# A change to a kernel

A Trainium2 kernel in raw Bass. Each change is traced through the code before it is run; then its result is given, and at the end why.

## The inputs

From the reference program:

~~~python
D_MODEL = 1024
BATCH = 1
SEQ = 1024
DEPTH = 2
GLA_HEADS = 4
GLA_DV = D_MODEL // 8
GLA_DK = GLA_DV // 2
GLA_LOWRANK = 16
GLA_TAU = 16.0
GLA_CHUNK = 64
DIFF_HEADS = 4
DIFF_DV = D_MODEL // 8
DIFF_DQK = DIFF_DV // 2
Q_BLOCK = 128
REL_BUCKETS = 32
REL_MAX_DIST = 128
MIX_WIDTH = GLA_HEADS * GLA_DV + DIFF_HEADS * DIFF_DV
D_FF = -(-8 * D_MODEL // (3 * 256)) * 256
RMS_EPS = 1e-6
IN_SIZES = [
    GLA_HEADS * GLA_DK,
    GLA_HEADS * GLA_DK,
    GLA_HEADS * GLA_DV,
    GLA_HEADS * GLA_DV,
    GLA_LOWRANK,
    DIFF_HEADS * 2 * DIFF_DQK,
    DIFF_HEADS * 2 * DIFF_DQK,
    DIFF_HEADS * DIFF_DV,
]
IN_WIDTH = sum(IN_SIZES)
IN_SPLITS = [int(s) for s in np.cumsum(IN_SIZES)[:-1]]
kernel_name = "hymba_gla_diffattn_t5bias_sandwich_adaln"
_drawn_inputs = setup_inputs
def setup_inputs(seed: int = 0) -> dict:
    key = jax.random.key(seed)
    ks = jax.random.split(key, 16)
    f32 = jnp.float32
    nrm = lambda k, shape, s: jax.random.normal(k, shape, f32) * s
    return {
        "x": nrm(ks[0], (BATCH, SEQ, D_MODEL), 1.0),
        "c": nrm(ks[1], (BATCH, D_MODEL), 1.0),
        "w_mod": nrm(ks[2], (DEPTH, D_MODEL, 6 * D_MODEL), 0.5 * D_MODEL ** -0.5),
        "b_mod": nrm(ks[3], (DEPTH, 6 * D_MODEL), 0.02),
        "norm_gains": 1.0 + nrm(ks[4], (DEPTH, 4, D_MODEL), 0.05),
        "w_in": nrm(ks[5], (DEPTH, D_MODEL, IN_WIDTH), D_MODEL ** -0.5),
        "w_gla_gate": nrm(ks[6], (DEPTH, GLA_LOWRANK, GLA_HEADS * GLA_DK), GLA_LOWRANK ** -0.5),
        "b_gla_gate": nrm(ks[7], (DEPTH, GLA_HEADS * GLA_DK), 0.1),
        "gla_norm": 1.0 + nrm(ks[8], (DEPTH, GLA_DV), 0.05),
        "diff_lambda": nrm(ks[9], (DEPTH, 4, DIFF_DQK), 0.1),
        "diff_norm": 1.0 + nrm(ks[10], (DEPTH, DIFF_DV), 0.05),
        "rel_bias": nrm(ks[11], (REL_BUCKETS, DIFF_HEADS), 0.5),
        "w_out": nrm(ks[12], (DEPTH, MIX_WIDTH, D_MODEL), MIX_WIDTH ** -0.5),
        "w_gate_up": nrm(ks[13], (DEPTH, D_MODEL, 2 * D_FF), D_MODEL ** -0.5),
        "w_down": nrm(ks[14], (DEPTH, D_FF, D_MODEL), D_FF ** -0.5),
    }
def setup_inputs(seed=0):
    import zlib
    import numpy as np
    out = dict(_drawn_inputs(seed))
    spreads = {}
    factors = {'b_gla_gate': 3.736, 'gla_norm': 4.142, 'diff_lambda': 4.811, 'diff_norm': 3.144}
    for name, (base, spread) in spreads.items():
        noise = np.random.default_rng([zlib.crc32(name.encode()), seed]).standard_normal(out[name].shape)
        drawn = base * np.exp(spread * noise) if base else spread * noise
        out[name] = __import__('jax').numpy.asarray(drawn.astype(out[name].dtype))
    for name, factor in factors.items():
        out[name] = (out[name] * factor).astype(out[name].dtype)
    return out
~~~

## The kernel

This version passes the check below. Parts that the changes do not touch are left out, as marked.

~~~python
import math
import numpy as np
import concourse.bass as bass
from concourse import mybir
from contextlib import ExitStack
F32 = mybir.dt.float32
F32R = mybir.dt.float32r
ACT = mybir.ActivationFunctionType
ALU = mybir.AluOpType
AX = mybir.AxisListType
D = 1024
S = 1024
L = 2
P = 128
KT = D // P
NT = S // P
HALF = 512
LOW = 16
DK = 64
DV = 128
CH = 64
HEADS = 4
# ... lines 23 to 32 left out
N_COL = N_GV + 4
N_OUT = N_COL + 16
N_FF = N_OUT + KT
N_DOWN = N_FF + 2 * JT
GROUPS = ((0, 1, 2), (3, 4, 5), (6, 7))
# ... lines 38 to 44 left out
RAW_USES = [sum(raw_of(s) == r for s in range(DSTEPS)) for r in range(3)]
P_A, P_B, P_G = 0, 8, 16
P_GN, P_DN, P_LAM, P_BG, NPAR = 48, 49, 50, 51, 53
R_BM, R_GAIN, R_REST, NKEPT = 0, MODS, MODS + 4 * KT, MODS + 4 * KT + 5
MOD1 = 2 * KT
MOD2 = MODS - MOD1
MRING = 4
ACCS = MODS // KT
# ... lines 53 to 62 stand in the diff
        sum(p) for p in STEPS[h][:b]) + (STEPS[h][b][0] if part else 0)
def halves_ended(h, b):
    a = steps_before(h, b, 0)
    return range(a // 8, (a + sum(STEPS[h][b])) // 8)
Y_PAIR = ((0, 1, 2, 3, 0, 1, 0, 1), (0, 1, 2, 3, 0, 1, 2, 3))
T_PAIR = ((2, 2, 2, 0, 1, 0, 2, 3), (2, 2, 3, 2, 3, 2, 3, 2))
T_AFTER = ((2, 2, 2, 4, 5, 4, 6, 7), (2, 2, 3, 2, 3, 2, 3, 2))
VK = 4
C_ID, C_MASK, C_LAM = 0, P, 2 * P
# ... lines 72 to 84 left out
    for at in range(3 * P - 1):
# ... lines 86 to 95 left out
def build(nc, x, c, w_mod, b_mod, gains, w_in, w_gate, b_gate, gla_norm, lam_w, diff_norm,
          rel_bias, w_out, w_gu, w_down, consts, onehot, skew, gates, out):
    ctx = ExitStack()
    with ctx:
        floor = -(-nc.sbuf_base // 32) * 32
        where = {"top": floor}
        def sb(name, shape, dt=F32, over=None, skip=0):
            if over is None:
                at = where[name] = where["top"]
                where["top"] += -(-math.prod(shape[1:]) // 8) * 32
            else:
                at = where[over] + 4 * skip
            return nc.alloc_sbuf_tensor_at(name, shape, dt, offset=at)
        def sem(name):
            return ctx.enter_context(nc.semaphore(name))
        hT = sb("hT", [P, 2, KT, S], F32R)
        wsp = sb("wsp", [P, 2, 2, SLOT], F32R)
        raw = sb("raw", [P, 2, SLOT])
        F = sb("F", [P, JT * S])
# ... lines 115 to 118 left out
        cur = sb("cur", [P, NPAR])
        gaT = sb("gaT", [LOW, 2, S], F32R)
        asp = sb("asp", [P, 2 * S], F32R, over="gaT")
        vtmp = sb("vtmp", [P, S], over="gaT")
# ... lines 123 to 130 left out
        ps = ctx.enter_context(nc.psum_tensor("ps", [P, 8, 512], F32))
        ident = cst[:, C_ID:C_ID + P]
        gmask = cst[:, C_MASK:C_MASK + P]
        Fq, Fgv, Fsr, Fgq, Fgk, Flg = 0, 8192, 12288, 16384, 18432, 20480
        Fk, Fv = (4096, 6144), (5120, 7168)
        Fp, Fat = 16384, 20480
# ... lines 137 to 161 left out
        def aslot(g, k, z):
            w = P * len(GROUPS[g])
            at = (2 * (k % 2) + z) * 3 * P if g < 2 else (2 * (k % 4) + z) * 2 * P
# ... lines 165 to 220 left out
        s_gv, s_gr = sem("s_gv"), sem("s_gr")
        s_fh, s_fe = sem("s_fh"), sem("s_fe")
        s_vt, s_ve, s_sr = sem("s_vt"), sem("s_ve"), sem("s_sr")
        s_gz = sem("s_gz")
        s_gs0 = sem("s_gs0")
        s_gsc, s_gD, s_gE, s_gC = sem("s_gsc"), sem("s_gD"), sem("s_gE"), sem("s_gC")
# ... lines 227 to 233 stand in the diff
        s_ex, s_rc, s_co, s_ad = sem("s_ex"), sem("s_rc"), sem("s_co"), sem("s_ad")
        s_at, s_ate, s_pv = sem("s_at"), sem("s_ate"), sem("s_pv")
        s_asq, s_ams, s_ars, s_on = sem("s_asq"), sem("s_ams"), sem("s_ars"), sem("s_on")
# ... lines 237 to 256 left out
        def own_share(m):
            if m < 3 or m > 14:
                return range(0)
            at = 0 if m == 3 else 2 + 3 * (m - 4) if m < 12 else 26 + 2 * (m - 12)
# ... lines 261 to 263 left out
        def evacuated(l, f, hf=1):
            return l * 24 + (f + 1 if f < NT else NT + 2 * (f - NT) + hf + 1)
# ... lines 266 to 275 left out
        def wait_y(eng, l, c, t):
            if c == 0 and t == 2:
                eng.wait_ge(s_pe, l * SLOTS + N_OUT + KT + CREDIT)
            elif c == 0:
                eng.wait_ge(s_y, l * 12 + (t + 1 if t < 2 else t))
            elif t in (2, 5, 7):
                eng.wait_ge(s_pe, l * SLOTS + N_DOWN + JT * (t // 3 + 1) + CREDIT)
            else:
                eng.wait_ge(s_y, l * 12 + 7 + t - t // 3 + 1)
# ... lines 285 to 291 stand in the diff
        @block.sync
        def _(sp):
            sp.dma_start(cst[:], consts).then_inc(s_cst, 16)
            at = 0
            for src in (gains.rearrange("l i (k p) -> (l i k) p", p=P), gla_norm, diff_norm,
                        b_gate.rearrange("l (k p) -> (l k) p", p=P),
                        c.rearrange("b (k p) -> (b k) p", p=P)):
                n = src.shape[0]
                sp.dma_start(rows_in[at:at + n, 0:P], src).then_inc(s_small, 16)
                at += n
# ... lines 302 to 320 left out
            for l in range(0, L):
                def load(g, r, dst, src):
                    sp.wait_ge(s_lo, g + 1)
                    apart(sp)
                    sp.dma_start(dst, src).then_inc(s_raw[r], 16)
# ... lines 326 to 386 left out
        def _(pool):
            def load_x(src, pairs):
                for i in pairs:
                    apart(pool)
                    pool.dma_start(F[:, 2048 * i:2048 * i + 2048].rearrange("p (t d) -> p t d", t=2),
                                   src[:, 2 * i:2 * i + 2, :]).then_inc(s_xl[i], 16)
# ... lines 393 to 409 left out
            def fetch(l, c, t):
# ... lines 411 to 414 left out
                src = xi if l == 0 and c == 0 else xv
                pool.dma_start(xt[t % 3], src[:, t, :]).then_inc(s_xr[t % 3], 16)
# ... lines 417 to 419 left out
            for l in range(0, L):
# ... lines 421 to 425 left out
                src = bass.AP(tensor=skew.tensor, offset=skew.offset + P - 1,
# ... lines 427 to 493 left out
        def _(act):
            def hi(l, n, np_=P, w=SLOT):
# ... lines 496 to 498 left out
                nc.scalar.activation(wsp[0:np_, r, 0, 0:w], raw[0:np_, r, 0:w],
                                     ACT.Copy).then_inc(s_hi, 1)
            def hi_ff(l, i, q):
# ... lines 502 to 505 left out
                nc.scalar.activation(wsp[:, r, 0, :], raw[:, r, :], ACT.Copy).then_inc(s_hi, 1)
            def pair(r):
                return ps[:, 2 * r:2 * r + 2, :].rearrange("p a b -> p (a b)")
# ... lines 509 to 512 left out
            for l in range(0, L):
# ... lines 514 to 538 left out
                def norm_hi(c, t):
# ... lines 540 to 543 left out
                    if c:
                        to = to.rearrange("p (a b) n -> p a b n", b=2)
                        src = as_k(vt[c][t % 2], c)
                    else:
                        src = kn(vt[c][t % 2])
                    nc.scalar.activation(to, src, ACT.Copy).then_inc(s_hh, 1)
# ... lines 550 to 563 left out
                def hT_hi(c0, t):
# ... lines 565 to 579 left out
                    nc.scalar.activation(hT[:, 0, :, t * P:t * P + P],
                                         F[:, Fv4 + D * (t % 4):Fv4 + D * (t % 4) + D]
                                         .rearrange("p (k n) -> p k n", k=KT),
                                         ACT.Copy).then_inc(s_hh, 1)
# ... lines 584 to 587 left out
                nc.scalar.activation(gaT[:, 0, :], pair(0)[0:LOW], ACT.Copy).then_inc(s_gah, 1)
                for n, dst in ((N_GK0, Fgk), (N_WG, None), (N_GK1, Fgk + S), (N_GQ0, Fgq),
# ... lines 590 to 592 left out
                    if dst is not None:
                        b = {N_GK0: 1, N_GK1: 0, N_GQ0: 1, N_GQ1: 0}[n]
                        nc.scalar.activation(F[:, dst:dst + S], pair(b), ACT.Copy).then_inc(s_tev, 1)
# ... lines 596 to 624 left out
                def column_scale(f):
                    return DK ** -0.5 if COLUMNS[f][0] == "q" else 1.0
                def column_out(f):
# ... lines 628 to 630 left out
                    nc.scalar.activation(column_to(f, 0, S), pair(f % 2), ACT.Copy,
                                         scale=column_scale(f)).then_inc(s_fe, 1)
                def half_out(f, hf):
# ... lines 634 to 642 stand in the diff
                    act.wait_ge(s_fe, evacuated(l, h))
                    o = F[:, Fsr + S * h:Fsr + S * h + S]
                    nc.scalar.activation(o, o, ACT.Silu).then_inc(s_gr, 1)
                def gla_square(t):
                    act.wait_ge(s_gO, l * NT + t + 1)
                    nc.scalar.activation(Wsq, ps[:, 7, :], ACT.Square).then_inc(s_gsq, 1)
# ... lines 649 to 658 left out
                gate_silu(2)
                gate_silu(3)
# ... lines 661 to 676 stand in the diff
                    seen = groups_before(b - 1) if b >= 1 else groups_before(NT - 1) - groups_before(NT)
                    act.wait_ge(s_at, 1 + g0 + (seen if b or h else 0))
                    act.wait_ge(s_mx, u0 + u + 1)
                    at = Fp + 2048 * (b % 2) + 1024 * m
                    nc.scalar.activation(F[:, at:at + n], pair(1 + m)[:, 0:n], ACT.Exp,
                                         bias=ast[:, A_NM + u:A_NM + u + 1],
                                         accum_out=ast[:, A_R + u:A_R + u + 1]
                                         ).then_inc(s_ex, 1)
                def hi_out(k):
# ... lines 686 to 692 stand in the diff
                        act.wait_ge(s_ol, 1 + l * 8 + HEADS)
# ... lines 694 to 738 stand in the diff
                    act.wait_ge(s_asq, 1 + b0 + b)
                    nc.scalar.activation(Wj, ps[:, 7, 0:DV], ACT.Square,
                                         accum_out=Wf[0][:, h * NT + b:h * NT + b + 1]
                                         ).then_inc(s_asq, 1)
                    nc.scalar.activation(F[:, Fq + h * S + b * DV:Fq + h * S + b * DV + DV],
                                         ps[:, 7, 0:DV], ACT.Copy).then_inc(s_on, 1)
                exps(0, 0, 0)
                exps(0, 0, 1)
# ... lines 747 to 760 stand in the diff
                y_square(0, 2, s_xss, y0(0) + 1)
                x_square(0, 1, s_yss, y0(2) + 1)
# ... lines 763 to 793 left out
                def hi_down(s):
# ... lines 795 to 797 left out
                    nc.scalar.activation(wdown(s, 0), raw_down(s, 4, 2), ACT.Copy).then_inc(s_hi, 1)
                def hi_act(s):
# ... lines 800 to 805 left out
                    nc.scalar.activation(aslot(g, k, 0), acts[:, k, c0:c0 + P * len(GROUPS[g])],
                                         ACT.Copy).then_inc(s_ah, 1)
                for i in range(0, JT // 2):
                    for jj in range(2):
# ... lines 810 to 818 left out
                        nc.scalar.activation(W[:, 1024 + 1024 * jj:2048 + 1024 * jj],
                                             pair(2 * jj), ACT.Silu).then_inc(s_f1, 1)
# ... lines 821 to 869 left out
        def _(dve):
            v = nc.vector
            def pair(r):
                return ps[:, 2 * r:2 * r + 2, :].rearrange("p a b -> p (a b)")
# ... lines 874 to 940 left out
            for l in range(0, L):
# ... lines 942 to 1011 left out
                def gla_gates(t):
                    at = l * NT + t
# ... lines 1014 to 1020 left out
                    dve.wait_ge(s_gsc, at + 1)
                    dve.wait_ge(s_gE, 1 + at)
# ... lines 1023 to 1029 left out
                    dve.wait_ge(s_gE, 1 + at + 1)
# ... lines 1031 to 1038 left out
                    v.tensor_tensor(a2(Wkd), k, a2(We[2]), ALU.mult).then_inc(s_gC, 1)
# ... lines 1040 to 1046 left out
                def gla_tile(t):
                    at = l * NT + t
                    dve.wait_ge(s_gA, at + 1)
                    v.tensor_copy(Wkn, ps[:, 4, 0:256])
                    v.tensor_tensor(Wam.rearrange("p (h n) -> p h n", h=HEADS),
                                    ps[:, 5, :].rearrange("p (h n) -> p h n", h=HEADS),
                                    gmask.unsqueeze(1).to_broadcast([P, HEADS, P]),
                                    ALU.mult).then_inc(s_gd, 1)
                    dve.wait_ge(s_gU, at + 1)
                    for e in range(2):
                        for p in range(2):
                            src, dst = Ws[2 * (t % 2) + e], Ws[(2 * (t % 2) + e + 1) % 4]
# ... lines 1059 to 1062 left out
                        last.then_inc(s_gS, 1)
                        dve.wait_ge(s_gS, at * 2 + (e + 1))
                    if t + 1 < NT:
                        gla_gates(t + 1)
                    dve.wait_ge(s_gsq, at + 1)
                    v.tensor_reduce(st[:, S_GSS:S_GSS + 4], Wsq.rearrange("p (h n) -> p h n", h=4),
                                    AX.X, ALU.add).then_inc(s_gss, 1)
                    dve.wait_ge(s_gss, at + 1)
                    v.tensor_scalar(st[:, S_GMS:S_GMS + 4], st[:, S_GSS:S_GSS + 4], 1.0 / DV, EPS,
                                    ALU.mult, ALU.add).then_inc(s_gms, 1)
                    lo_sums(N_COL + t + 2)
                    dve.wait_ge(s_grs, at + 1)
                    o = F[:, Fgv + 512 * t:Fgv + 512 * t + 512]
                    v.tensor_tensor(o.rearrange("p (h n) -> p h n", h=HEADS),
                                    ps[:, 7, :].rearrange("p (h n) -> p h n", h=HEADS),
                                    st[:, S_GRS:S_GRS + HEADS].unsqueeze(2)
                                    .to_broadcast([P, HEADS, DV]), ALU.mult).then_inc(s_gG, 1)
# ... lines 1080 to 1082 left out
                for t in range(NT):
# ... lines 1084 to 1087 left out
                    v.tensor_copy(F[:, Fgv + 512 * t:Fgv + 512 * t + 512], ps[:, t, :]
                                  ).then_inc(s_gv, 1)
                lo_sums(N_GV + 5)
                for t in range(NT):
# ... lines 1092 to 1116 stand in the diff
                    at, n = l * 64 + h * 16 + 2 * b + m, (b + 1) * P
                    w = min(n, NEAR)
                    dve.wait_ge(s_qk, 1 + at + 1)
                    near = pair(1 + m)[:, n - w:n]
                    o = h * NEAR + NEAR - w
                    v.tensor_tensor(near, near, bias[:, o:o + w], ALU.add).then_inc(s_ba, 1)
                    dve.wait_ge(s_ba, at + 1)
                    v.tensor_reduce(ast[:, A_NM + 2 * b + m:A_NM + 2 * b + m + 1],
                                    pair(1 + m)[:, 0:n], AX.X, ALU.max, negate=True
                                    ).then_inc(s_mx, 1)
                def combine(h, b):
# ... lines 1128 to 1134 left out
                    v.tensor_scalar(ast[:, A_CO + b:A_CO + b + 1], ast[:, A_R + i:A_R + i + 1],
                                    ast[:, A_RI + i + 1:A_RI + i + 2], cur[:, P_LAM:P_LAM + 1],
                                    ALU.mult, ALU.mult).then_inc(s_co, 1)
# ... lines 1138 to 1140 left out
                    v.scalar_tensor_tensor(p0, p1, ast[:, A_CO + b:A_CO + b + 1], p0,
                                           ALU.mult, ALU.add).then_inc(s_ad, 1)
                def head_mean(h):
                    a = slice(NT * h, NT * h + NT)
                    at = (l * HEADS + h) * 4
                    dve.wait_ge(s_on, 1 + l * 32 + 8 * h + 8)
                    dve.wait_ge(s_ad, l * 32 + 8 * h + 8)
                    v.reciprocal(Wf[2][:, a], Wf[1][:, a]).then_inc(s_fin, 1)
                    dve.wait_ge(s_fin, at + 1)
                    v.tensor_tensor(Wf[3][:, a], Wf[0][:, a], Wf[2][:, a], ALU.mult).then_inc(s_fin, 1)
                    dve.wait_ge(s_fin, at + 2)
                    v.tensor_tensor(Wf[3][:, a], Wf[3][:, a], Wf[2][:, a], ALU.mult).then_inc(s_fin, 1)
                    dve.wait_ge(s_fin, at + 3)
                    v.tensor_scalar(Wf[4][:, a], Wf[3][:, a], 1.0 / DV, EPS, ALU.mult, ALU.add
                                    ).then_inc(s_ams, 1)
                def head_scale(h):
                    a = slice(NT * h, NT * h + NT)
                    dve.wait_ge(s_ars, l * HEADS + h + 1)
                    v.tensor_tensor(Wf[3][:, a], Wf[5][:, a], Wf[2][:, a], ALU.mult).then_inc(s_fin, 1)
                    dve.wait_ge(s_fin, (l * HEADS + h) * 4 + 4)
                    o = F[:, Fq + S * h:Fq + S * h + S].rearrange("p (b n) -> p b n", b=NT)
                    v.tensor_tensor(o, o, Wf[3][:, a].unsqueeze(2).to_broadcast([P, NT, DV]),
                                    ALU.mult).then_inc(s_ov, 1)
                def lo_out(k):
                    n = N_OUT + k
                    dve.wait_ge(s_hi, l * SLOTS + n + 1)
                    v.tensor_tensor(wres(k, 1), raw[:, n % 2, :], wres(k, 0).bitcast(F32),
                                    ALU.subtract).then_inc(s_lo, 1)
                def head(h):
                    for b in range(NT):
                        combine(h, b)
                        if h == 0 and b == 7:
                            gated(2)
                        for m in range(2):
                            if b < NT - 1:
                                maxes(h, b + 1, m)
# ... lines 1177 to 1186 stand in the diff
                        for i in halves_ended(h, b):
                            f = NT + i // 2
# ... lines 1189 to 1214 stand in the diff
                    j = yj(l, c, t)
                    dve.wait_ge(s_yss, j + 1)
                    v.tensor_scalar(st[:, S_MS + 8 + t:S_MS + 9 + t], st[:, S_SS + 8 + t:S_SS + 9 + t],
                                    1.0 / D, EPS, ALU.mult, ALU.add).then_inc(s_yms, 1)
                def y_mul(c, t):
# ... lines 1220 to 1223 left out
                    v.scalar_tensor_tensor(tmp[c][t % 2], as8(c, t, pair(Y_PAIR[c][t])),
                                           st[:, S_RS + 8 + t:S_RS + 9 + t], as8(c, t, gb),
                                           ALU.mult, ALU.mult).then_inc(s_yu, 1)
# ... lines 1227 to 1232 left out
                def x_mean(c, t):
                    j = yj(l, c, t)
                    dve.wait_ge(s_xss, j + 1)
                    v.tensor_scalar(st[:, S_MS + 16 + t:S_MS + 17 + t],
                                    st[:, S_SS + 16 + t:S_SS + 17 + t],
                                    1.0 / D, EPS, ALU.mult, ALU.add).then_inc(s_xms, 1)
                def x_scale(c, t):
# ... lines 1240 to 1242 left out
                    src = xt[t % 3].rearrange("p (a n) -> p a n", a=4) if c else xt[t % 3]
                    v.tensor_scalar(xn[c][t % 2], src, st[:, S_RS + 16 + t:S_RS + 17 + t], None,
                                    ALU.mult).then_inc(s_xn, 1)
                def norm_v(c, t):
# ... lines 1247 to 1251 left out
                    src = pair(T_PAIR[1 - c][t])
# ... lines 1253 to 1257 left out
                def norm_lo(c, t):
                    dve.wait_ge(s_hh, nj(l, c, t) + 1)
                    to, top = hT[:, 1, :, t * P:t * P + P], hT[:, 0, :, t * P:t * P + P].bitcast(F32)
                    if c:
                        to = to.rearrange("p (a b) n -> p a b n", b=2)
                        top = top.rearrange("p (a b) n -> p a b n", b=2)
                        src = as_k(vt[c][t % 2], c)
                    else:
                        src = kn(vt[c][t % 2])
                    v.tensor_tensor(to, src, top, ALU.subtract).then_inc(s_hl, 1)
# ... lines 1268 to 1273 left out
                y_mean(0, 2)
                y_sum(0, 1)
                y_mul(0, 2)
# ... lines 1277 to 1283 stand in the diff
                norm_v(0, 0)
                x_scale(0, 2)
                y_mean(0, 3)
# ... lines 1287 to 1337 left out
                for j in range(JT):
# ... lines 1339 to 1353 left out
                    v.tensor_tensor(F[:, j * 1024:j * 1024 + 1024],
                                    W[:, 1024 + 1024 * (j % 2):2048 + 1024 * (j % 2)],
                                    pair(2 * (j % 2) + 1), ALU.mult).then_inc(s_f2, 1)
# ... lines 1357 to 1423 left out
        def _(pe):
            mm = nc.tensor.matmul
            def pair(r):
                return ps[:, 2 * r:2 * r + 2, :].rearrange("p a b -> p (a b)")
# ... lines 1428 to 1434 left out
            nc.tensor.transpose(ps[:, 1, P:P + L * MODS], rows_in[0:L * MODS, P:2 * P],
                                ident[0:L * MODS, 0:L * MODS]).then_inc(s_rows, 1)
# ... lines 1437 to 1451 left out
            for l in range(0, L):
                def split(n):
                    pe.wait_ge(s_lo, l * SLOTS + n + 1 + CREDIT)
# ... lines 1455 to 1505 left out
                for i in range(4):
                    p, hf = i // 2, i % 2
# ... lines 1508 to 1541 left out
                def fill(a, b):
                    for s in range(a, b):
                        f, hf, k = s // 16, s // 8 % 2, s % 8
                        late, n = f >= NT, N_COL + f
                        bank = hf if late else 2 * (f % 2) + hf
                        if s % 16 == 0:
                            split(n)
                        if k == 0:
                            if f < 2:
                                pe.wait_ge(s_gv, l * NT + 2 * f + 2)
                            elif f < NT:
                                pe.wait_ge(s_fe, evacuated(l, f - 2))
# ... lines 1554 to 1560 stand in the diff
                                     lambda z: wsp[:, n % 2, z, k * P:k * P + P],
                                     lambda z: hT[:, z, k, HALF * hf:HALF * hf + HALF],
                                     k == 0, k == KT - 1)
                        if s % 16 == 7 and late:
# ... lines 1565 to 1580 stand in the diff
                    fill(16 * t, 16 * t + 6)
                    if t == 0:
                        pe.wait_ge(s_gv, l * NT + NT)
                    pe.wait_ge(s_gC, at + 1)
                    for p in range(2):
                        nc.tensor.transpose(ps[:, 4, p * P:p * P + P], Wkd[:, p * P:p * P + P],
                                            ident)
                    for h in range(HEADS):
                        p, b = h // 2, DK * (h % 2)
                        last = mm(ps[:, 5, h * P:h * P + P], Wke[:, p * P:p * P + P],
# ... lines 1591 to 1599 left out
                    pe.wait_ge(s_gd, at + 1)
# ... lines 1601 to 1609 left out
                    pe.wait_ge(s_gG, 1 + at)
                    for h in range(HEADS):
                        o = Fgv + 512 * t + h * DV
                        mm(ps[:, 7, h * DV:(h + 1) * DV], Wam[:, h * P:h * P + P],
                           F[:, o:o + DV], start=(h == 0), stop=False, skip_group_check=True)
                    pe.wait_ge(s_gS, at * 2 + 1)
                    for h in range(HEADS):
                        p = h // 2
                        o = ps[:, 7, h * DV:(h + 1) * DV]
# ... lines 1619 to 1621 left out
                                      Ws[2 * (t % 2) + e][:, p * P:p * P + P],
                                      start=False, stop=(e == 1), skip_group_check=True)
# ... lines 1624 to 1639 stand in the diff
                    if b == 0:
                        pe.wait_ge(s_fe, evacuated(l, (7, 8, 11, 14)[h]))
                    for c0 in range(0, n, 512):
                        w = min(512, n - c0)
                        for m in range(2):
                            rows = slice(DK * m, DK * m + DK)
                            last = mm(pair(1 + m)[:, c0:c0 + w],
                                      F[rows, Fq + h * S + b * P:Fq + h * S + b * P + P],
                                      F[rows, Fk[h % 2] + c0:Fk[h % 2] + c0 + w],
                                      start=True, stop=True)
                            if c0 + w == n:
                                last.then_inc(s_qk, 1)
# ... lines 1652 to 1669 stand in the diff
                    last.then_inc(s_pv, 1)
# ... lines 1671 to 1716 stand in the diff
                        for z, zz in ((0, 0), (0, 1), (1, 0)):
                            for h in range(2):
                                last = mm(pair(p)[:, 512 * h:512 * h + 512], stat(z, k), wgt(zz, k, h),
# ... lines 1720 to 1722 left out
                def out_tile(t, ks):
                    if ks[0] == 0 and t >= 3:
                        if t == 3:
                            pe.wait_ge(s_ol, 1 + l * 8 + 8)
                        else:
# ... lines 1728 to 1747 stand in the diff
                out_tile(4, low)
                turn(0, 1)
                out_tile(4, high).then_inc(s_y, 1)
                turn(0, 2)
                out_tile(5, low)
                turn(0, 3)
                out_tile(5, high).then_inc(s_y, 1)
                turn(0, 4)
                out_tile(6, range(KT)).then_inc(s_y, 1)
                out_tile(7, low)
                turn(0, 5)
                out_tile(7, high).then_inc(s_y, 1)
# ... lines 1760 to 1838 left out
~~~

## The check

Each version is built for the chip and then run in the instruction-level simulator with its race detector on. The run must end, and the outputs must be finite and agree with the reference within bounds. A version can fail by a data race, a semaphore race, a deadlock, NaN or inf, wrong values, a read of memory that it has not written, or a refusal by the build. The simulator fills memory that was never written with NaN and refuses most reads of bytes that still belong to an earlier tile.

## Change 1, to the kernel above

~~~diff
--- before.py
+++ after.py
@@ -53,10 +53,10 @@
 COLUMNS = (("gr", 0), ("gr", 1), ("gr", 2), ("gr", 3), ("q", 0), ("k", 0), ("v", 0), ("q", 1),
            ("k", 1), ("v", 1), ("q", 2), ("k", 2), ("v", 2), ("q", 3), ("k", 3), ("v", 3))
 EARLY = 4
-STEPS = (((3, 3), (3, 3), (0, 0), (0, 0), (3, 3), (3, 3), (4, 0), (0, 0)),
-         ((0, 3), (3, 3), (4, 3), (3, 3), (4, 3), (3, 3), (4, 3), (3, 3)),
-         ((0, 3), (3, 3), (4, 3), (3, 3), (4, 3), (3, 3), (4, 3), (3, 3)),
-         ((0, 0),) * 8)
+STEPS = (((3, 3), (3, 3), (0, 0), (0, 2), (3, 3), (3, 3), (2, 0), (0, 0)),
+         ((0, 2), (3, 2), (3, 3), (3, 3), (3, 2), (3, 3), (3, 2), (3, 2)),
+         ((0, 3), (3, 2), (3, 4), (3, 3), (4, 3), (3, 4), (3, 2), (4, 4)),
+         ((0, 4), (4, 0), (0, 0), (0, 0), (0, 0), (0, 0), (0, 0), (0, 0)))
 O_AT = (2, 3, 0, 4, 5, 1)
 def steps_before(h, b, part):
     return EARLY + sum(sum(p) for hh in range(h) for p in STEPS[hh]) + sum(
@@ -227,7 +227,7 @@
         s_gA, s_gd, s_gU, s_gS = sem("s_gA"), sem("s_gd"), sem("s_gU"), sem("s_gS")
         s_gO, s_gsq, s_gss, s_gms = sem("s_gO"), sem("s_gsq"), sem("s_gss"), sem("s_gms")
         s_grs, s_gG = sem("s_grs"), sem("s_gG")
-        s_oT, s_ov = sem("s_oT"), sem("s_ov")
+        s_of, s_oT, s_ov = sem("s_of"), sem("s_oT"), sem("s_ov")
         s_oh, s_ol = sem("s_oh"), sem("s_ol")
         s_fin = sem("s_fin")
         s_qk, s_ba, s_mx = sem("s_qk"), sem("s_ba"), sem("s_mx")
@@ -285,7 +285,11 @@
         def down_step(l, s):
             return l * SLOTS + N_DOWN + s
         def groups_before(b):
-            return b + max(0, b - 4)
+            return b + max(0, b - 4) + b // NT
+        def group_tiles(b, g):
+            return range((0, 4, 7)[g], min((4, 7, 8)[g], b + 1))
+        def turned_in(g, w):
+            return ps[:, 7, DV:DV + w] if g == 1 else ps[:, 6, 0:w]
         xv = out.rearrange("(t p) d -> p t d", p=P)
         def apart(eng):
             eng.nop(nofuse=True)
@@ -634,9 +638,11 @@
                     if hf == 0:
                         act.wait_ge(s_fh, l * NT + f - NT + 1)
                         if COLUMNS[f][0] == "v":
-                            act.wait_ge(s_vt, l * HEADS * 2 + 2 * COLUMNS[f][1])
+                            act.wait_ge(s_vt, (l * HEADS + COLUMNS[f][1] - 1) * 2 + 1)
                     else:
                         act.wait_ge(s_pe, l * SLOTS + N_COL + f + 1 + CREDIT)
+                        if COLUMNS[f][0] == "v":
+                            act.wait_ge(s_vt, (l * HEADS + COLUMNS[f][1] - 1) * 2 + 2)
                     nc.scalar.activation(column_to(f, HALF * hf, HALF * hf + HALF), ps[:, hf, :],
                                          ACT.Copy, scale=column_scale(f)).then_inc(s_fe, 1)
                 def gate_silu(h):
@@ -661,16 +667,15 @@
                 def oT_hi(h):
                     act.wait_ge(s_pe, l * SLOTS + N_OUT + CREDIT)
                     if h < HEADS:
-                        act.wait_ge(s_sr, l * HEADS + h + 1)
+                        act.wait_ge(s_sr, l * 8 + 2 * h + 2)
                         nc.scalar.activation(hT[:, 0, h, :], F[:, Fsr + S * h:Fsr + S * h + S],
                                              ACT.Copy).then_inc(s_oh, 1)
                     else:
-                        act.wait_ge(s_oT, l * 8 + h + 1)
-                        src = pair(0) if h < 2 * HEADS - 1 else pair(3)
-                        nc.scalar.activation(hT[:, 0, h, :], src, ACT.Copy,
+                        act.wait_ge(s_oT, l * HEADS + h - HEADS + 1)
+                        nc.scalar.activation(hT[:, 0, h, :], pair(3), ACT.Copy,
                                              scale=cur[:, P_DN:P_DN + 1]).then_inc(s_oh, 1)
                 def counts(h):
-                    return l * 64 + h * 16, l * 32 + h * 8, l * 48 + h * 12
+                    return l * 64 + h * 16, l * 32 + h * 8, l * 52 + h * 13
                 def exps(h, b, m):
                     u0, b0, g0 = counts(h)
                     n, u = (b + 1) * P, 2 * b + m
@@ -686,7 +691,7 @@
                     n = N_OUT + k
                     act.wait_ge(s_raw[n % 2], raw_in(l, n))
                     if k < 2:
-                        act.wait_ge(s_oT, l * 8 + HEADS)
+                        act.wait_ge(s_of, l * 8 + 8)
                     elif k == 2:
                         act.wait_ge(s_pv, 1 + l * 32 + 24)
                     elif k < 5:
@@ -694,45 +699,42 @@
                     elif k < 6:
                         act.wait_ge(s_pv, 1 + l * 32 + 32)
                     else:
-                        act.wait_ge(s_at, 1 + l * 48 + 48)
+                        act.wait_ge(s_at, 1 + l * 52 + 52)
                     nc.scalar.activation(wres(k, 0), raw[:, n % 2, :], ACT.Copy).then_inc(s_hi, 1)
                 def head(h):
                     u0, b0, g0 = counts(h)
                     def probs(b, g):
                         j = groups_before(b) + g
-                        w = min(512, (b + 1) * P - 512 * g)
+                        w = P * len(group_tiles(b, g))
                         act.wait_ge(s_at, 1 + g0 + j + 1)
                         act.wait_ge(s_pv, 1 + b0 + b)
-                        nc.scalar.activation(F[:, Fat + 512 * g:Fat + 512 * g + w], ps[:, 6, 0:w],
-                                             ACT.Copy).then_inc(s_ate, 1)
+                        o = Fat + P * group_tiles(b, g)[0]
+                        nc.scalar.activation(F[:, o:o + w], turned_in(g, w), ACT.Copy
+                                             ).then_inc(s_ate, 1)
                     for b in range(NT):
-                        if b < NT - 1:
-                            exps(h, b + 1, 0)
-                        elif h < HEADS - 1:
-                            exps(h + 1, 0, 0)
-                        if b < NT - 1:
-                            exps(h, b + 1, 1)
-                        elif h < HEADS - 1:
-                            exps(h + 1, 0, 1)
                         if b:
                             outs(h, b - 1)
                         elif h:
                             outs(h - 1, NT - 1)
-                        probs(b, 0)
-                        if b >= 4:
-                            probs(b, 1)
+                        for m in range(2):
+                            if b < NT - 1:
+                                exps(h, b + 1, m)
+                            elif h < HEADS - 1:
+                                exps(h + 1, 0, m)
+                        for g in range(groups_before(b + 1) - groups_before(b)):
+                            probs(b, g)
                         for i in halves_ended(h, b):
                             f, hf = NT + i // 2, i % 2
                             half_out(f, hf)
                             if hf and f < 14:
                                 hi(l, N_COL + f + 2)
                         if h == HEADS - 1:
-                            if 1 <= b <= 4:
-                                oT_hi(b - 1)
-                            if b in (4, 5, 6):
-                                oT_hi(b)
-                            if b in (5, 6):
-                                hi_out(b - 5)
+                            if b < 2:
+                                hi_out(b)
+                            elif b < 6:
+                                oT_hi(b - 2)
+                            else:
+                                hi_out(b - 4)
                 def outs(h, b):
                     u0, b0, g0 = counts(h)
                     act.wait_ge(s_pv, 1 + b0 + b + 1)
@@ -747,14 +749,12 @@
                 for h in range(0, HEADS):
                     head(h)
                 outs(HEADS - 1, NT - 1)
-                for k in range(2, 5):
-                    hi_out(k)
-                oT_hi(2 * HEADS - 1)
-                for k in range(5, KT):
-                    hi_out(k)
+                for h in range(HEADS):
+                    oT_hi(HEADS + h)
+                    hi_out(4 + h)
                 def y0(t):
                     return yj(l, 0, t)
-                act.wait_ge(s_ate, 1 + l * 48 + 48)
+                act.wait_ge(s_ate, 1 + l * 52 + 52)
                 y_square(0, 0, s_xss, yj(l, 0, 0))
                 y_square(0, 1, s_yss, y0(0) + 1)
                 x_square(0, 0, s_yss, y0(1) + 1)
@@ -1092,25 +1092,24 @@
                     gla_tile(t)
                     if l == 0 and t == 4:
                         own_mod_columns()
-                def values_out(h):
+                def values_out(h, g):
+                    dve.wait_ge(s_vt, (l * HEADS + h) * 2 + g + 1)
+                    o = Fv[h % 2] + HALF * g
+                    v.tensor_copy(F[:, o:o + HALF], ps[:, g, :]).then_inc(s_ve, 1)
+                def gated(h):
+                    dve.wait_ge(s_gr, l * HEADS + h + 1)
                     for g in range(2):
-                        dve.wait_ge(s_vt, (l * HEADS + h) * 2 + g + 1)
-                        o = Fv[h % 2] + HALF * g
-                        v.tensor_copy(F[:, o:o + HALF], ps[:, g, :]).then_inc(s_ve, 1)
-                def gated(h):
-                    dve.wait_ge(s_oT, l * 8 + h + 1)
-                    dve.wait_ge(s_gr, l * HEADS + h + 1)
-                    o = F[:, Fsr + S * h:Fsr + S * h + S]
-                    v.scalar_tensor_tensor(o, pair(0), cur[:, P_GN:P_GN + 1], o,
-                                           ALU.mult, ALU.mult).then_inc(s_sr, 1)
+                        dve.wait_ge(s_of, l * 8 + 2 * h + g + 1)
+                        o = F[:, Fsr + S * h + HALF * g:Fsr + S * h + HALF * g + HALF]
+                        v.scalar_tensor_tensor(o, ps[:, g, :], cur[:, P_GN:P_GN + 1], o,
+                                               ALU.mult, ALU.mult).then_inc(s_sr, 1)
                 def oT_lo(h):
                     dve.wait_ge(s_oh, l * 8 + h + 1)
                     if h < HEADS:
                         v.tensor_tensor(hT[:, 1, h, :], F[:, Fsr + S * h:Fsr + S * h + S],
                                         hT[:, 0, h, :].bitcast(F32), ALU.subtract).then_inc(s_ol, 1)
                     else:
-                        src = pair(0) if h < 2 * HEADS - 1 else pair(3)
-                        v.scalar_tensor_tensor(hT[:, 1, h, :], src, cur[:, P_DN:P_DN + 1],
+                        v.scalar_tensor_tensor(hT[:, 1, h, :], pair(3), cur[:, P_DN:P_DN + 1],
                                                hT[:, 0, h, :].bitcast(F32), ALU.mult,
                                                ALU.subtract).then_inc(s_ol, 1)
                 def maxes(h, b, m):
@@ -1177,10 +1176,12 @@
                             elif h < HEADS - 1:
                                 maxes(h + 1, 0, m)
                         if b == 0 and h:
-                            values_out(h)
+                            values_out(h, 0)
+                        if h == 1 and b == 0 or h > 1 and b == 2:
+                            values_out(h, 1)
                         if b == 1 and h:
                             head_mean(h - 1)
-                        if b == 2 and h:
+                        if b == 3 and h:
                             head_scale(h - 1)
                         if h == 0 and b in (2, 3, 7):
                             gated({2: 0, 3: 1, 7: 3}[b])
@@ -1189,26 +1190,26 @@
                             if i % 2 and f < 14:
                                 lo(l, N_COL + f + 2)
                         if h == HEADS - 1:
-                            if 1 <= b <= 4:
-                                oT_lo(b - 1)
-                            if b in (4, 5, 6):
-                                oT_lo(b)
-                            if b in (5, 6):
-                                lo_out(b - 5)
+                            if b < 2:
+                                lo_out(b)
+                            elif b < 6:
+                                oT_lo(b - 2)
+                            else:
+                                lo_out(b - 4)
                 dve.wait_ge(s_bias, l * 16 + 16)
                 maxes(0, 0, 0)
                 maxes(0, 0, 1)
-                values_out(0)
+                values_out(0, 0)
+                values_out(0, 1)
                 for h in range(0, HEADS):
                     head(h)
                 head_mean(HEADS - 1)
-                for k in range(2, 4):
-                    lo_out(k)
+                oT_lo(HEADS)
+                lo_out(4)
                 head_scale(HEADS - 1)
-                lo_out(4)
-                oT_lo(2 * HEADS - 1)
-                for k in range(5, KT):
-                    lo_out(k)
+                for h in range(1, HEADS):
+                    oT_lo(HEADS + h)
+                    lo_out(4 + h)
                 def as8(c, t, a):
                     return a.rearrange("p (a n) -> p a n", a=8) if c and t % 2 else a
                 def y_mean(c, t):
@@ -1277,7 +1278,7 @@
                 x_mean(0, 0)
                 x_mean(0, 1)
                 y_sum(0, 2)
-                dve.wait_ge(s_oT, l * 8 + 8)
+                dve.wait_ge(s_oT, l * HEADS + HEADS)
                 x_scale(0, 0)
                 x_scale(0, 1)
                 x_mean(0, 2)
@@ -1554,7 +1555,7 @@
                             elif f in (8, 10, 13):
                                 pe.wait_ge(s_ve, (l * HEADS + {8: 0, 10: 1, 13: 2}[f]) * 2 + hf + 1)
                             elif f == 9:
-                                pe.wait_ge(s_sr, l * HEADS + 2)
+                                pe.wait_ge(s_sr, l * 8 + 2 + hf + 1)
                             else:
                                 pe.wait_ge(s_fe, evacuated(l, f - 1, hf))
                         last = three(ps[:, bank, :],
@@ -1565,16 +1566,15 @@
                             last.then_inc(s_fh, 1)
                         if s % 16 == 15:
                             last.then_inc(s_pe, 1)
-                def turn_values(h):
+                def turn_values(h, g):
                     f = {0: 6, 1: 9, 2: 12, 3: 15}[h]
                     if h == 1:
-                        pe.wait_ge(s_sr, l * HEADS + HEADS)
-                    for g in range(2):
-                        pe.wait_ge(s_fe, evacuated(l, f, g))
-                        for t in range(4 * g, 4 * g + 4):
-                            last = nc.tensor.transpose(ps[:, g, t % 4 * P:t % 4 * P + P],
-                                                       vtmp[:, t * P:t * P + P], ident)
-                        last.then_inc(s_vt, 1)
+                        pe.wait_ge(s_sr, l * 8 + 6 + g + 1)
+                    pe.wait_ge(s_fe, evacuated(l, f, g))
+                    for t in range(4 * g, 4 * g + 4):
+                        last = nc.tensor.transpose(ps[:, g, t % 4 * P:t % 4 * P + P],
+                                                   vtmp[:, t * P:t * P + P], ident)
+                    last.then_inc(s_vt, 1)
                 apart(pe)
                 for t in range(NT):
                     at = l * NT + t
@@ -1624,16 +1624,16 @@
                     last.then_inc(s_gO, 1)
                 def to_features(h):
                     pe.wait_ge(s_gG, 1 + l * NT + NT)
-                    if h == 0:
-                        pe.wait_ge(s_fe, evacuated(l, 8))
-                    elif h == 2:
-                        pe.wait_ge(s_fe, evacuated(l, 9))
-                    else:
-                        pe.wait_ge(s_sr, l * HEADS + h)
-                    for t in range(NT):
-                        o = Fgv + 512 * t + DV * h
-                        last = nc.tensor.transpose(pair(0)[:, t * P:t * P + P], F[:, o:o + DV], ident)
-                    last.then_inc(s_oT, 1)
+                    for g in range(2):
+                        if h % 2:
+                            pe.wait_ge(s_sr, l * 8 + 2 * (h - 1) + g + 1)
+                        else:
+                            pe.wait_ge(s_fe, evacuated(l, 8 + h // 2, g))
+                        for t in range(4 * g, 4 * g + 4):
+                            o = Fgv + 512 * t + DV * h
+                            last = nc.tensor.transpose(ps[:, g, t % 4 * P:t % 4 * P + P],
+                                                       F[:, o:o + DV], ident)
+                        last.then_inc(s_of, 1)
                 def scores(h, b):
                     n = (b + 1) * P
                     pe.wait_ge(s_ex, 1 + l * 64 + h * 16 + 2 * b)
@@ -1652,18 +1652,23 @@
                 def turned(h, b, g):
                     if g == 0:
                         pe.wait_ge(s_ad, l * 32 + h * 8 + b + 1)
-                    pe.wait_ge(s_ate, 1 + l * 48 + h * 12 + groups_before(b) + g)
-                    for t in range(4 * g, min(4 * g + 4, b + 1)):
+                    elif g == 1:
+                        pe.wait_ge(s_on, 1 + l * 32 + h * 8 + b)
+                    else:
+                        pe.wait_ge(s_ate, 1 + l * 52 + h * 13 + groups_before(b) + 1)
+                    tiles = group_tiles(b, g)
+                    for t in tiles:
                         o = Fp + 2048 * (b % 2) + P * t
-                        last = nc.tensor.transpose(ps[:, 6, t % 4 * P:t % 4 * P + P],
+                        at = P * (t - tiles[0])
+                        last = nc.tensor.transpose(turned_in(g, P * len(tiles))[:, at:at + P],
                                                    F[:, o:o + P], ident)
                     last.then_inc(s_at, 1)
                 def weighted(h, b):
                     b0 = l * 32 + h * 8
                     pe.wait_ge(s_on, 1 + b0 + b)
-                    pe.wait_ge(s_ate, 1 + l * 48 + h * 12 + groups_before(b + 1))
-                    if b == 0:
-                        pe.wait_ge(s_ve, (l * HEADS + h) * 2 + 2)
+                    pe.wait_ge(s_ate, 1 + l * 52 + h * 13 + groups_before(b + 1))
+                    if b in (0, 4):
+                        pe.wait_ge(s_ve, (l * HEADS + h) * 2 + 1 + b // 4)
                     for t in range(b + 1):
                         last = mm(ps[:, 7, 0:DV], F[:, Fat + P * t:Fat + P * t + P],
                                   values(h, t), start=(t == 0), stop=(t == b))
@@ -1671,46 +1676,14 @@
                 def to_features_d(h):
                     pe.wait_ge(s_ov, l * HEADS + h + 1)
                     if h == 0:
-                        pe.wait_ge(s_ve, (l * HEADS + 3) * 2 + 2)
-                    else:
+                        pe.wait_ge(s_on, 1 + l * 32 + 32)
+                        pe.wait_ge(s_ate, 1 + l * 52 + 52)
+                    if h:
                         pe.wait_ge(s_ol, 1 + l * 8 + HEADS + h)
                     for t in range(NT):
                         o = Fq + S * h + DV * t
-                        last = nc.tensor.transpose(pair(0 if h < 3 else 3)[:, t * P:t * P + P],
-                                                   F[:, o:o + DV], ident)
+                        last = nc.tensor.transpose(pair(3)[:, t * P:t * P + P], F[:, o:o + DV], ident)
                     last.then_inc(s_oT, 1)
-                def head(h):
-                    for b in range(NT):
-                        if b < NT - 1:
-                            scores(h, b + 1)
-                        elif h < HEADS - 1:
-                            scores(h + 1, 0)
-                        a = NT * 16 + steps_before(h, b, 0)
-                        if b == 0 and h:
-                            turn_values(h)
-                        if h == 0 and b in (2, 3, 7):
-                            to_features({2: 0, 3: 1, 7: 3}[b])
-                        if h == HEADS - 1 and b in (4, 5, 6):
-                            to_features_d(b - 4)
-                        fill(a, a + STEPS[h][b][0])
-                        if b:
-                            weighted(h, b - 1)
-                        elif h:
-                            weighted(h - 1, NT - 1)
-                        turned(h, b, 0)
-                        fill(a + STEPS[h][b][0], a + sum(STEPS[h][b]))
-                        if b >= 4:
-                            turned(h, b, 1)
-                        if h == 0 and b == 6:
-                            to_features(2)
-                turn_values(0)
-                pe.wait_ge(s_gd, l * NT + NT)
-                pe.wait_ge(s_gS, l * NT * 2 + NT * 2)
-                scores(0, 0)
-                fill(NT * 16, NT * 16 + EARLY)
-                for h in range(0, HEADS):
-                    head(h)
-                weighted(HEADS - 1, NT - 1)
                 def y_mms(c, t, stat, wgt, ks, k_end):
                     p = Y_PAIR[c][t]
                     for k in ks:
@@ -1728,20 +1701,61 @@
                             pe.wait_ge(s_yu, 1 + yj(l, 0, {4: 0, 5: 1, 6: 4, 7: 5}[t]) + 1)
                     return y_mms(0, t, lambda z, k: hT[:, z, k, t * P:t * P + P],
                                  lambda zz, k, h: wres(k, zz)[:, 512 * h:512 * h + 512], ks, KT - 1)
+                def out_first(k):
+                    split(N_OUT + k)
+                    pe.wait_ge(s_ol, 1 + l * 8 + k + 1)
+                    pe.wait_ge(s_ve, (l * HEADS + 3) * 2 + 2)
+                    out_tile(0, (k,))
+                def head(h):
+                    for b in range(NT):
+                        if b < NT - 1:
+                            scores(h, b + 1)
+                        elif h < HEADS - 1:
+                            scores(h + 1, 0)
+                        a = NT * 16 + steps_before(h, b, 0)
+                        if b == 0 and h:
+                            turn_values(h, 0)
+                        if h == 1 and b == 0:
+                            turn_values(h, 1)
+                        if h == 0 and b in (2, 3):
+                            to_features(b - 2)
+                        if b:
+                            weighted(h, b - 1)
+                        elif h:
+                            weighted(h - 1, NT - 1)
+                        fill(a, a + STEPS[h][b][0])
+                        turned(h, b, 0)
+                        if b >= 4:
+                            turned(h, b, 1)
+                        if h > 1 and b == 2:
+                            turn_values(h, 1)
+                        if h == 0 and b in (6, 7):
+                            to_features(b - 4)
+                        if h == HEADS - 1 and b in (5, 6):
+                            out_first(b - 5)
+                        fill(a + STEPS[h][b][0], a + sum(STEPS[h][b]))
+                        if b == NT - 1:
+                            turned(h, b, 2)
+                turn_values(0, 0)
+                turn_values(0, 1)
+                pe.wait_ge(s_gd, l * NT + NT)
+                pe.wait_ge(s_gS, l * NT * 2 + NT * 2)
+                scores(0, 0)
+                fill(NT * 16, NT * 16 + EARLY)
+                for h in range(0, HEADS):
+                    head(h)
+                weighted(HEADS - 1, NT - 1)
                 pe.wait_ge(s_ex, 1 + l * 64 + 64)
                 for k in range(KT):
                     split(N_OUT + k)
-                    if k == 0:
-                        pe.wait_ge(s_ol, 1 + l * 8 + 7)
-                    elif k == KT - 1:
-                        pe.wait_ge(s_ol, 1 + l * 8 + 8)
-                    for t in GROUPS[0]:
+                    pe.wait_ge(s_ol, 1 + l * 8 + k + 1)
+                    for t in GROUPS[0][1 if k < 2 else 0:]:
                         last = out_tile(t, (k,))
                         if k == KT - 1 and t < 2:
                             last.then_inc(s_y, 1)
                     last.then_inc(s_pe, 1)
-                    if k == 2:
-                        to_features_d(HEADS - 1)
+                    if k < HEADS:
+                        to_features_d(k)
                 low, high = range(0, 4), range(4, KT)
                 out_tile(3, range(KT)).then_inc(s_y, 1)
                 turn(0, 0)
~~~

### Trace

**Step 1. The hunks.**
- STEPS is redistributed; EARLY stays 4.
- New semaphore s_of. groups_before gains b // NT, and group_tiles and turned_in put group 1 in bank 7 columns DV onward and groups 0 and 2 in bank 6.
- half_out: per-half s_vt waits on vtmp.
- oT_hi: s_sr counts 8 per layer, s_oT 4, diff heads always in pair(3) (banks 6, 7).
- counts: 48/12 become 52/13. hi_out: s_of, 52.
- ACT head: outs before exps, new probs, moved hi_out and oT_hi. Its tail interleaves them.
- DVE: values_out and gated per half; lo_out, oT_lo, head_scale moved.
- PE: turn_values and to_features per half, turned over three groups, out_first added, head moved below out_tile, final k loop changed.

**Step 2. Do the step sums still cover the columns?** Head 0 sums 6+6+0+2+6+6+2+0 = 28, so 4 becomes 32. Head 1 adds 2+5+6+6+5+6+5+5 = 40, giving 72. Head 2 adds 3+5+7+6+7+7+5+8 = 48, giving 120. Head 3 adds 8, giving 128, which is the eight late columns times 16.
Halves end as follows: f8 at head 0 b0, b1; f9 at b4, b6; f10 at head 1 b2, b3; f11 at b4, b6; f12 at head 1 b7 and head 2 b1; f13 at head 2 b3, b4; f14 at b5, b6; f15 at head 2 b7 and head 3 b1.

**Step 3. Are q, k and v present in time?** scores(2, 0) runs at head 1 b7 and waits for f11, evacuated by ACT at b6. scores(3, 0) at head 2 b7 waits for f14, evacuated at b6. turn_values(2, 0) at head 2 b0 needs f12 half 0 (head 1 b7), and turn_values(2, 1) at b2 needs half 1 (b1). turn_values(3, 0) and (3, 1) need f15 halves from head 2 b7 and head 3 b1. Each producer sits in an earlier iteration, so none of these waits closes a cycle.

**Step 4. Can a fill and a transpose meet in bank 0 or 1?** Transposes into these banks stand at step 0 (turn_values 0), 16 (to_features 0, 1), 32 (to_features 2, 3 and turn_values 1), 72 (turn_values(2, 0), bank 0), 87 minus 4 = 83 (turn_values(2, 1), bank 1), 120 and 128. At 83 the open half is f13 half 0 in bank 0, while the transpose writes bank 1; f12 half 1 has left it by the s_fe wait. f13 half 1 begins at step 88 in b3 and waits for s_ve of values_out(2, 1), issued by DVE at b2. At 72 half 9 has not begun. f9 half hf waits s_sr 2 + hf + 1, which is gated(1) of that half: counts 3 and 4. turn_values(1, g) waits 7 and 8, gated(3). The even to_features wait s_fe of f8 and f9, the odd ones s_sr 1, 2 and 5, 6. All previous readers are covered.

**Step 5. Is vtmp overwritten early?** f9 half 0 waits s_vt ≥ 8l + 1, f12 halves 8l + 3 and 8l + 4, f15 halves 8l + 5 and 8l + 6. These equal turn_values(0, 0), (1, 0), (1, 1), (2, 0), (2, 1), counted by h·2 + g + 1; the half-1 wait for f9 is 2. The halves of vtmp match the transposes' tiles 4g to 4g + 3.

**Step 6. The group arithmetic.** groups_before gives 0, 1, 2, 3, 4, 6, 8, 10, 13. At b = 4 group 1 is tile 4; at b = 7 the groups are 0–3, 4–6, 7. Group 1 spans columns 128 to 512 at most, so it fits bank 7. probs writes Fat + P·tiles[0], and weighted reads Fat + P·t: the same addresses. exps at b = 0 takes seen = 10 − 13 = −3, so s_at covers the earlier head's b = 6, whose Fp half is overwritten; b = 1 takes 0, covering b = 7.

**Step 7. Does turned(b, 0) lack its s_ate wait now?** The general wait is gone for g == 0. Bank 6 was last read by probs(b − 1, 0), or by probs(7, 2) of the former head. weighted(h, b − 1), earlier on PE, waits `groups_before(b + 1)` in its own index, so all those copies are complete; at b = 0 weighted(h − 1, 7) waits 13. At h = 0, b = 0 no attention copy precedes in the layer, and PE has waited s_gd, s_gS and s_ad. Group 2 waits groups_before(7) + 1 = 11, that is probs(7, 0).

**Step 8. Bank 7 is now shared.** The PSUM page of the Trainium skill makes disjoint columns of one bank collide too. turned(b, 1) waits s_on 1 + 8h + b: outs(h, b − 1) has finished its Square and Copy in order. weighted(h, b) waits s_ate for every group, so ACT's read of columns 128 onward is over before PE writes columns 0 to 127. No sum is open in the bank when the transposes write it.

**Step 9. ACT order, outs first.** At b, outs(h, b − 1) needs weighted(h, b − 1). Before that on PE stands scores(h, b + 1), waiting on exps(h, b) from ACT's b − 1. At head 0 b3 to_features(1) also stands before it and needs gated(0), DVE b2, after maxes(0, 3); scores(0, 3) is in PE b2. No cycle. At head 0 b7, to_features(3) waits gated(2), which follows combine(0, 7) on DVE; gated(2) needs to_features(2) of PE b6, whose f9 half 1 is evacuated by ACT b6 after probs(6, 1). Closed.

**Step 10. out_first.** At head 3 b5 and b6 PE waits lo_out(0), lo_out(1) (DVE b0, b1), oT_lo(0), oT_lo(1) (b2, b3) and s_ve for values_out(3, 1) (b2). Tile 0 goes to pair(0), banks 0 and 1, and nothing else uses these afterwards, since to_features_d moved to pair(3). hT is free: oT_hi waits s_pe N_OUT, and the last fill is b1. hi_out(0), hi_out(1) wait s_of 8, all eight halves of to_features. hi_out(3) at b7 meets s_ol 1 + 8l + 4 from oT_lo(3) at b5. The body of wres is left out; its waits agree with regions freed.

**Step 11. The tail.** For k = 0, 1 only tiles 1, 2 run; tile 0 already has both terms. s_pe still rises once per k. to_features_d(0) waits s_on 32 and s_ate 52, freeing banks 7 and 6; to_features_d(h) waits s_ol 4 + h, so both reads of pair(3) are over, as oT_lo follows oT_hi. k = 4 needs oT_lo(4), fed at k = 0. to_features_d(3) at k = 3 needs s_ov 4: DVE reaches head_scale(3) after oT_lo(4) and lo_out(4), neither dependent on it. out_tile(3) waits s_ol 8 before pair(3). s_oT is 4 per layer, matching the wait before x_scale.

**Step 12. What is unseen.** The SP load loop, the Pool body and the values of semaphore totals are left out, so a stale count there cannot be excluded. out_tile is defined before out_first. The new s_of adds one semaphore.

**Step 13. Weighing.** No fault was found. The riskiest new access is group 1 in bank 7 beside the weighted output, closed by `pe.wait_ge(s_on, 1 + l * 32 + h * 8 + b)` and by the s_ate wait in weighted. The forecast is a pass.

Verdict before the run: it passes the check (chance of passing: 85 in 100).

### Result

The version passed the check. It also gave the right result on a Trainium2 chip.

## Why change 1 passed

A near version failed with a data race:

~~~text
PsumBankConflict: PSUM bank conflict (core 0): Activation READ(ps) and the earlier PE WRITE(ps) both use PSUM bank 7, partitions 0-31, and nothing orders them: the earlier instruction is PE instruction #1394 and engine Activation is only synchronized with PE instructions through #1389.
Prior Instruction I-9744 :  PE Matmult out=[dt.float32@ps_set+3712:[[4096, 128], [1, 128]]] in=[dt.float32@cst_54_set:[[260, 128], [1, 128]], dt.float32@F_52_set+16896:[[22528, 128], [1, 128]]] start_tensor_calc=True stop_tensor_calc=True is_transpose=True tile_size=(128, 128) tile_position=(0, 0)  update:S[s_at]++1
[cut]
~~~

From that version to this one:

~~~diff
--- before.py
+++ after.py
@@ -713,16 +713,13 @@
                                              ).then_inc(s_ate, 1)
                     for b in range(NT):
-                        if b < NT - 1:
-                            exps(h, b + 1, 0)
-                        elif h < HEADS - 1:
-                            exps(h + 1, 0, 0)
-                        if b < NT - 1:
-                            exps(h, b + 1, 1)
-                        elif h < HEADS - 1:
-                            exps(h + 1, 0, 1)
                         if b:
                             outs(h, b - 1)
                         elif h:
                             outs(h - 1, NT - 1)
+                        for m in range(2):
+                            if b < NT - 1:
+                                exps(h, b + 1, m)
+                            elif h < HEADS - 1:
+                                exps(h + 1, 0, m)
                         for g in range(groups_before(b + 1) - groups_before(b)):
                             probs(b, g)
@@ -1656,5 +1653,7 @@
                     if g == 0:
                         pe.wait_ge(s_ad, l * 32 + h * 8 + b + 1)
-                    elif g == 2:
+                    elif g == 1:
+                        pe.wait_ge(s_on, 1 + l * 32 + h * 8 + b)
+                    else:
                         pe.wait_ge(s_ate, 1 + l * 52 + h * 13 + groups_before(b) + 1)
                     tiles = group_tiles(b, g)
@@ -1677,4 +1676,7 @@
                 def to_features_d(h):
                     pe.wait_ge(s_ov, l * HEADS + h + 1)
+                    if h == 0:
+                        pe.wait_ge(s_on, 1 + l * 32 + 32)
+                        pe.wait_ge(s_ate, 1 + l * 52 + 52)
                     if h:
                         pe.wait_ge(s_ol, 1 + l * 8 + HEADS + h)
@@ -1718,9 +1720,9 @@
                         if h == 0 and b in (2, 3):
                             to_features(b - 2)
-                        fill(a, a + STEPS[h][b][0])
                         if b:
                             weighted(h, b - 1)
                         elif h:
                             weighted(h - 1, NT - 1)
+                        fill(a, a + STEPS[h][b][0])
                         turned(h, b, 0)
                         if b >= 4:
~~~

The weak point is bank 7. `turned_in` puts group 1 at `ps[:, 7, DV:DV + w]`, beside the weighted sum in `ps[:, 7, 0:DV]`, which ACT reads twice in `outs`. The PSUM skill page gives the rule: engines collide per bank and quadrant, even on disjoint columns, so separate columns protect nothing.

In `turned`, group 1 waits `pe.wait_ge(s_on, 1 + l * 32 + h * 8 + b)`, which needs the Copy of `outs(h, b - 1)`; the Square precedes it on ACT. In the other direction, `weighted` waits `s_ate` for every group, so ACT has left columns DV onward.

The near version had no wait for group 1. Its PE write is at ps_set+3712, which is 7·512 + 128, from F offset 16896, which is Fp + 512: tile 4 at b = 4, the single tile of its group. ACT was ordered only through #1389, likely the last matmul of `weighted(h, 3)`; four group 0 transposes then lead to #1394. The message does not name the ACT read; likely it is one in `outs`.

`to_features_d(0)` writes bank 7 through `pair(3)` after `weighted(3, 7)`. There the added `s_on` and `s_ate` waits close the same hazard; that failure was not run. Before this change group 1 went to bank 6, which `outs` never reads.

The trace in hindsight. Step 8 decided it: it states the bank rule and quotes the effect of the `s_on` wait that the near version lacked; step 11 does the same for `to_features_d(0)`. The sums 32, 72, 120, 128, the group list ending in 13, and the `s_vt` and `s_sr` counts recompute correctly.

Step 10 is false in "nothing else uses these afterwards": `Y_PAIR[0]` gives pair 0 to tiles 4 and 6 too, and `out_tile` makes them wait on `s_yu` of tiles 0 and 4 first, so no harm follows.

Step 10's remark on `wres` and step 12's on SP and Pool rested on left-out lines; the pass settles those doubts for the simulator, and the chip run gave right values.

To carry over. When a change moves a PE output into columns of a PSUM bank that another engine already reads, check that waits order every access to the whole bank in both directions, including later transposes that reach it through a pair.
